# A change to a kernel

A Trainium2 kernel in raw Bass. Each change is traced through the code before it is run; then its result is given, and at the end why.

## The inputs

From the reference program:

~~~python
D_MODEL = 1024
BATCH = 1
SEQ = 512
DEPTH = 1
DEC_BATCH = 1
DEC_SEQ = 32
PAST_LEN = 128
CHUNK = 64
WINDOW = 128
WIN_CHUNKS = WINDOW // CHUNK
BAND = (WIN_CHUNKS + 1) * CHUNK
D_MIX = D_MODEL
HEAD_DIM = 64
N_HEADS = 8
N_KV_HEADS = 2
GQA_GROUP = N_HEADS // N_KV_HEADS
D_ATTN = N_HEADS * HEAD_DIM
D_KV = N_KV_HEADS * HEAD_DIM
D_CONV = D_MIX - D_ATTN
CONV_WIDTH = 3
D_FF = 2816
D_PLE = 256
RMS_EPS = 1e-6
ATTN_SCALE = HEAD_DIM ** -0.5
Q_END = D_ATTN
K_END = Q_END + D_KV
V_END = K_END + D_KV
B_END = V_END + D_CONV
C_END = B_END + D_CONV
D_IN = C_END + D_CONV
kernel_name = 'hymba_swa_sink_shortconv_macaron_ple_step'
_drawn_inputs = setup_inputs
def setup_inputs(seed: int = 0) -> dict:
    key = jax.random.key(seed)
    ks = iter(jax.random.split(key, 40))
    nrm = lambda shape, scale=1.0: jax.random.normal(next(ks), shape, jnp.float32) * scale
    gain = lambda dim: 1.0 + nrm((DEPTH, dim), 0.01)
    return {
        'x_prompt': nrm((BATCH, SEQ, D_MODEL)),
        'x_sample': nrm((DEC_BATCH, DEC_SEQ, D_MODEL)),
        'cache_attn_k': nrm((DEPTH, DEC_BATCH, WINDOW, N_KV_HEADS, HEAD_DIM)),
        'cache_attn_v': nrm((DEPTH, DEC_BATCH, WINDOW, N_KV_HEADS, HEAD_DIM)),
        'cache_conv': nrm((DEPTH, DEC_BATCH, CONV_WIDTH - 1, D_CONV)),
        'p_prompt': nrm((DEPTH, BATCH, SEQ, D_PLE)),
        'p_sample': nrm((DEPTH, DEC_BATCH, DEC_SEQ, D_PLE)),
        'norm_ffn1_pre': gain(D_MODEL),
        'w_ffn1_gate_up': nrm((DEPTH, D_MODEL, 2 * D_FF), D_MODEL ** -0.5),
        'w_ffn1_down': nrm((DEPTH, D_FF, D_MODEL), D_FF ** -0.5),
        'norm_ffn1_post': gain(D_MODEL),
        'norm_mix_pre': gain(D_MODEL),
        'w_in': nrm((DEPTH, D_MODEL, D_IN), D_MODEL ** -0.5),
        'conv_w': nrm((DEPTH, CONV_WIDTH, D_CONV), CONV_WIDTH ** -0.5),
        'attn_sinks': nrm((DEPTH, N_HEADS), 0.5),
        'norm_attn_out': gain(D_ATTN),
        'norm_conv_out': gain(D_CONV),
        'w_out': nrm((DEPTH, D_MIX, D_MODEL), D_MIX ** -0.5),
        'norm_mix_post': gain(D_MODEL),
        'norm_ffn2_pre': gain(D_MODEL),
        'w_ffn2_gate_up': nrm((DEPTH, D_MODEL, 2 * D_FF), D_MODEL ** -0.5),
        'w_ffn2_down': nrm((DEPTH, D_FF, D_MODEL), D_FF ** -0.5),
        'norm_ffn2_post': gain(D_MODEL),
        'norm_ple_pre': gain(D_MODEL),
        'w_ple_gate': nrm((DEPTH, D_MODEL, D_MODEL), D_MODEL ** -0.5),
        'w_ple_proj': nrm((DEPTH, D_PLE, D_MODEL), D_PLE ** -0.5),
        'norm_ple_post': gain(D_MODEL),
    }
def setup_inputs(seed=0):
    import zlib
    import numpy as np
    out = dict(_drawn_inputs(seed))
    spreads = {}
    factors = {'norm_ffn1_pre': 5.996,
     'norm_ffn1_post': 8.0,
     'norm_mix_pre': 3.765,
     'attn_sinks': 64.0,
     'norm_attn_out': 198.06,
     'norm_conv_out': 198.196,
     'norm_mix_post': 46.658,
     'norm_ffn2_pre': 197.291,
     'norm_ffn2_post': 200.0,
     'norm_ple_pre': 171.639,
     'norm_ple_post': 200.0,
     'cache_conv': 4.669}
    for name, (base, spread) in spreads.items():
        noise = np.random.default_rng([zlib.crc32(name.encode()), seed]).standard_normal(out[name].shape)
        drawn = base * np.exp(spread * noise) if base else spread * noise
        out[name] = __import__('jax').numpy.asarray(drawn.astype(out[name].dtype))
    for name, factor in factors.items():
        out[name] = (out[name] * factor).astype(out[name].dtype)
    return out
~~~

## The kernel

This version passes the check below. Parts that the changes do not touch are left out, as marked.

~~~python
from contextlib import ExitStack
import concourse.bass as bass
from concourse import mybir
F32 = mybir.dt.float32
F32R = mybir.dt.float32r
ALU = mybir.AluOpType
ACT = mybir.ActivationFunctionType
AX_X = mybir.AxisListType.X
P = 128
SLOTS = 4
MAXK = 11
A, B = 0, 1
def encoder_layer(nc, t):
    SEQ, D = t["x_prompt"].shape[1:]
    DEC = t["x_sample"].shape[1]
    T = SEQ + DEC
    HT = T // 2
    KD = D // P
    FF = t["w_ffn1_down"].shape[1]
    KF = FF // P
    WINDOW = t["cache_attn_k"].shape[2]
    KP = t["p_prompt"].shape[3] // P
    DA = t["norm_attn_out"].shape[1]
    KA = DA // P
    CHUNK, DH = 64, 64
    SCALE = DH ** -0.5
    EPS = 1e-6
    NCH = SEQ // CHUNK
    TB = SEQ - HT
    XT = SEQ // P + 1
# ... lines 31 to 52 left out
    before = [max([b for b in range(c) if slot_of[b] == slot_of[c]], default=None) for c in range(NCHUNK)]
# ... lines 54 to 67 left out
    BLOCK = {1: (0, 0), 2: (0, 1), 7: (1, 2), 5: (1, 3), 6: (2, 4), 3: (2, 5), 4: (3, 6)}
# ... lines 69 to 88 left out
    SUM_HALF = [A, B] + [A, B, A, B] + [A, A, B, B] + [A, B, A, B] + [A, A, B, B] + [A, B]
    SUMMED = [8, 16, 30, 40, 38, 48, 52, 62, 60, 64, 76, 80, 88, 96, 110, 118, 120, 128, 140, 144]
    PLE_UNITS = [(i, h) for g in (0, 2) for h in (A, B) for i in (g, g + 1)]
    TASKS = [(c, p) for p in range(2) for c in range(NCH)] + [("sample", 0)]
    NTASK = len(TASKS)
    MIX_ATTN0 = 10
    ctx = ExitStack()
    with ctx:
        def sb(name, shape, dt=F32):
            return ctx.enter_context(nc.sbuf_tensor(name, shape, dt))
# ... lines 99 to 153 left out
        (m_hi, zv, v_band, v_mixed, probs, probs_t, k_cache, v_cache, k_new, k_own, v_own, conv_rows, conv_new, rmix, ssm,
         sinks, sink, nsink, mx, nm, se, es) = at(
             UPPER, ("m_hi", [P, KD, T], F32R), ("zv", [P, T], F32), ("v_band", [P, NCH - 1, P], F32), ("v_mixed", [P, NCH - 2, P], F32),
             ("probs", [P, 2, 2, 3 * CHUNK], F32), ("probs_t", [P, 2, 4, P], F32),
# ... lines 158 to 161 left out
             ("sinks", [P, 8], F32), ("sink", [P, 3, 2], F32), ("nsink", [P, 3, 2], F32),
             ("mx", [P, 2, 2], F32), ("nm", [P, 2, 2], F32), ("se", [P, 2, 2], F32), ("es", [P, 2, 2], F32))
        y_out = at(UPPER + 20 * TILE, ("y_out", [P, KD, T], F32))
        LATE = HT % P
        pT_hi, pT_lo, y_ple, p_tok, out_tok, y_gain, rms_tok, rstd_tok, late = at(
            LOWER, ("pT_hi", [P, 2 * KP, T], F32R), ("pT_lo", [P, 2 * KP, T], F32R), ("y_ple", [P, KD, T], F32),
            ("p_tok", [P, XT, T], F32), ("out_tok", [P, XT, D], F32), ("y_gain", [P, KD, T], F32),
# ... lines 169 to 176 stand in the diff
        EARLY = range(C0["up2"], C0["up2"] + 3)
        def chunk_part(c, part):
            if stage_of[c][:2] != "up":
                return w_split[:, slot_of[c], part, 0:width_of[c], :]
            if c in EARLY:
                return w_early[c - EARLY[0]][:, part]
            if c == EARLY[-1] + 1:
# ... lines 184 to 190 left out
        def job_blocks(j, part, first, last):
            return (odd_blocks if j % 2 else even_blocks)[:, part, first:last, :]
# ... lines 193 to 210 left out
        p2_bank = misc[:, 3, 0:HT]
# ... lines 212 to 241 left out
        scored, max_made, neg_max, sink_arg = sem("scored"), sem("max_made"), sem("neg_max"), sem("sink_arg")
        exp_made, den_made, den_inv, probs_ready = sem("exp_made"), sem("den_made"), sem("den_inv"), sem("probs_ready")
        turned_p, probs_turned, pv_done, attn_ready = sem("turned_p"), sem("probs_turned"), sem("pv_done"), sem("attn_ready")
# ... lines 245 to 250 left out
        stored, state_stored, state_moved = sem("stored"), sem("state_stored"), sem("state_moved")
        MIX_UNITS = [(m, h) for g in range(0, len(MIX), 4) for h in (A, B)
                     for m in (("c3", "x3", "c2", "x2") if (g, h) == (12, B) else MIX[g:g + 4])]
        TASKS_A = NCH + (HT - 1) // CHUNK + 1
        OUT_SQUARES = [(kind, h, k) for kind, n in (("y", KD // 2), ("r", KD)) for h in (A, B) for k in range(n)]
        MIX_SQUARES = [(0, k) for k in range(KA)] + [(n, k) for n in (1, 3) for k in (0, 1)] + \
                      [(2, k) for k in range(KA)] + [(n, k) for n in (1, 3) for k in (2, 3)]
# ... lines 258 to 263 stand in the diff
            c = TASKS[d][0]
# ... lines 265 to 271 stand in the diff
        down = {s: t[w][0].rearrange("(j k p) (m c) -> m j p k c", j=2, p=P, c=P)
                for s, w in (("down1", "w_ffn1_down"), ("down2", "w_ffn2_down"))}
        w_in = t["w_in"][0].rearrange("(k p) n -> p k n", p=P)
        w_out, w_gate, w_proj = t["w_out"][0], t["w_ple_gate"][0], t["w_ple_proj"][0]
        def chunk_loads(c):
            s, j, slot = stage_of[c], c - C0[stage_of[c]], raw[:, slot_of[c]]
            cols = slice(j * P, j * P + P)
            if s == "mix":
                kind = MIX[j]
                if kind[0] == "q":
                    n = int(kind[1])
                    return [(slot[:, 0:KD, e * DH:(e + 1) * DH],
                             w_in[:, :, e * DA // 2 + n * DH:e * DA // 2 + (n + 1) * DH]) for e in range(2)]
# ... lines 285 to 288 left out
            if s == "out":
                return [(slot[e * DH:(e + 1) * DH, 0:KA, :],
                         w_out[e * DA // 2:(e + 1) * DA // 2, cols].rearrange("(k p) n -> p k n", p=DH))
# ... lines 292 to 295 left out
        def used(c):
# ... lines 297 to 306 left out
            i, pos = divmod(j, 4)
# ... lines 308 to 315 left out
        def p_parts(dst, n):
            if n == 0:
                src = p_rest.rearrange("p (k n) -> p k n", k=KP)
                return [(dst[:].rearrange("p (k h) t -> p h k t", h=2)[:, B, :, TB:HT], src)]
            k = n - 1
            return [(dst[:, 2 * k, 0:HT], misc[:, 2 + k, 0:HT]), (dst[:, 2 * k + 1, 0:TB], misc[:, 2 + k, HT:SEQ])]
# ... lines 322 to 325 left out
        def out_banks(tt):
            return (misc[:, 0:2], misc[:, 2:4], misc[:, 0:2], misc[:, 2:4], bank[:, 0:2])[tt]
        TOKEN_SUMS = [((0, 1), misc[:, 3, 0:2]), ((2, 3, 4), bank[:, 2:4, 0:1].rearrange("p b c -> p (b c)"))]
        def token_sum_at(tt):
            return (misc[:, 3, 0:1], misc[:, 3, 1:2], bank[:, 2, 0:1], bank[:, 3, 0:1], bank[:, 3, 1:2])[tt]
# ... lines 331 to 334 left out
        turned_at = [misc[:, 0:2], misc[:, 2:4], bank[:, 2:4], misc[:, 0:2]]
# ... lines 336 to 340 left out
        SHARED = 4
# ... lines 342 to 345 left out
        def sum_bank(n):
            return misc[:, sum_place(n), 0:HT]
        block = ctx.enter_context(nc.Block())
        @block.sync
        def _(sp):
# ... lines 351 to 360 left out
            def load_up(s, first, last):
                for c in range(C0[s] + first, C0[s] + last):
# ... lines 363 to 374 left out
            def load_short(cs):
                for c in cs:
                    wait_raw(c)
                    for dst, src in chunk_loads(c):
                        sp.dma_start(dst, src).then_inc(w_loaded[slot_of[c]], 16)
            def load_gains():
                rows = "a (k p) -> (a k) p"
                for name in ("norm_ffn1_post", "norm_mix_pre", "norm_mix_post", "norm_ffn2_pre", "norm_ffn2_post",
                             "norm_ple_pre", "norm_ple_post"):
                    sp.dma_start(g_rows[COL[name]:COL[name] + KD, :], t[name].rearrange(rows, p=P)).then_inc(g_in, 16)
                for name, n, src in (("norm_conv_out", KA, t["norm_conv_out"].rearrange(rows, p=P)),
                                     ("conv_w", 3 * KA, t["conv_w"].rearrange("a j (k p) -> (a j k) p", p=P)),
                                     ("cache_conv", 2 * KA, t["cache_conv"].rearrange("a b j (k p) -> (a b j k) p", p=P))):
                    sp.dma_start(g_rows[COL[name]:COL[name] + n, :], src).then_inc(g_in, 16)
                at = COL["norm_attn_out"]
                for e in range(2):
                    sp.dma_start(g_rows[at:at + KA, e * DH:(e + 1) * DH],
                                 t["norm_attn_out"][0, e * DA // 2:(e + 1) * DA // 2].rearrange("(k p) -> k p", p=DH))\
# ... lines 393 to 401 left out
            for s, d in (("up1", "down1"), ("up2", "down2")):
# ... lines 403 to 409 left out
                if s == "up1":
                    mix, flat, rows = C0["mix"], "a b w g d -> (a b w) (g d)", "a b j (k p) -> (a b j k) p"
                    load_short(range(mix, mix + SLOTS))
                    sp.wait_ge(unit_done, U0["mix"])
                    for name, dst in (("k", k_cache), ("v", v_cache)):
                        sp.dma_start(dst[:], t[f"cache_attn_{name}"][0, 0].rearrange("w g d -> w (g d)")).then_inc(cache_in, 16)
# ... lines 416 to 418 left out
                    for name, prompt, sample in (("k", k_new[:], k_own[:]), ("v", v_band[:, NCH - 2, :], v_own[:])):
# ... lines 420 to 424 left out
                    for name, at in (("prompt", 0), ("sample", 2 * KA)):
                        sp.dma_start(t[f"new_conv_{name}"].rearrange(rows, p=P), conv_new[at:at + 2 * KA, :])\
# ... lines 427 to 433 left out
            for tt in (0, 1, 2, XT - 1, 3):
                dst = t["y_prompt"][0, tt * P:(tt + 1) * P, :] if tt < XT - 1 else t["y_sample"][0]
                for part in range(2):
# ... lines 437 to 441 left out
                    sp.dma_start(dst[:, cols], out_tok[0:token_tile(tt), tt, cols]).then_inc(stored, 16)
# ... lines 443 to 445 left out
        def _(pool):
# ... lines 447 to 452 left out
            def add(s, dst, first, i=0, per=0):
# ... lines 454 to 457 left out
                if first:
                    if s:
                        pool.wait_ge(summed, i * per + s)
                    nc.gpsimd.tensor_copy(dst, sq[:, s % 2, :]).then_inc(summed, 1)
                else:
                    pool.wait_ge(summed, i * per + s)
                    nc.gpsimd.tensor_tensor(dst, dst, sq[:, s % 2, :], ALU.add).then_inc(summed, 1)
# ... lines 465 to 496 left out
            nc.gpsimd.memset(v_mixed[:], 0.0).then_inc(corners_cleared, 1)
# ... lines 498 to 520 left out
        def _(act):
            def split_hi(c, i=0):
# ... lines 523 to 535 left out
                nc.scalar.activation(chunk_part(c, 0), chunk_raw(c), ACT.Copy).then_inc(hi_made, 1)
            def square(src, s, i=0, per=0):
                if s >= 2:
                    act.wait_ge(summed, i * per + (s - 1))
                return nc.scalar.activation(sq[:, s % 2, :], src, ACT.Square)
# ... lines 541 to 547 left out
            def high(ci, k, h):
                nc.scalar.activation(x_high(ci, k, h), half(r, k, h), ACT.Copy, scale=gain(CHAIN[ci][1], k))\
# ... lines 550 to 565 left out
            def token_hi(n, b):
                act.wait_ge(*((x_scaled[n], 2), (x_scaled[n], 1), (t_made[n], 3), (t_made[n], 2), (t_made[n], 1),
                              (x_scaled[n], 4), (t_made[n], 4))[b])
                nc.scalar.activation(t_hi[:, b], t_raw[:, b], ACT.Copy).then_inc(t_hi_made[n], 1)
            def block_hi(n, s, j, m):
# ... lines 571 to 581 left out
                nc.scalar.activation(job_blocks(j, 0, *SPLITS[m]), split_source(s, j, m), ACT.Copy)\
                    .then_inc(block_hi_made[n], 1)
            def keep_p1(n, j):
# ... lines 585 to 587 left out
                nc.scalar.activation(p1_kept_at, chain_bank(j), ACT.Copy).then_inc(p1_kept[n], 1)
            def keep_u2(n, j):
# ... lines 590 to 592 left out
                nc.scalar.activation(u2_kept_at(j), chain_bank(j), ACT.Copy).then_inc(u2_kept[n], 1)
            def keep_u4(n, j):
# ... lines 595 to 597 left out
                nc.scalar.activation(u4_kept_at, chain_bank(j), ACT.Copy).then_inc(u4_kept[n], 1)
# ... lines 599 to 641 left out
            def hidden_hi(n, h, g):
# ... lines 643 to 650 left out
                nc.scalar.activation(h_hi[:, a:b, h * HT:(h + 1) * HT], h_raw[:, a:b, h * HT:(h + 1) * HT], ACT.Copy)\
                    .then_inc(h_hi_made[n], 1)
            def evacuate(u, y_tile, s, i=0):
                act.wait_ge(unit_done, i * 4 + (u + 1))
                square(psum(u), s, i, 4).then_inc(squared, 1)
                nc.scalar.activation(y_tile, psum(u), ACT.Copy).then_inc(y_ready, 1)
            def second_half(c, step, i=0):
                for j in range(4):
                    split_hi(c + SLOTS + j, i)
                    if j == 1:
                        step(B, 0)
                step(B, 1)
            def group(c, step, i=0):
                step(A, 0), step(A, 1)
                second_half(c, step, i)
            def p_hi(n):
                act.wait_ge(p_turned, n + 1)
                for dst, src in p_parts(pT_hi, n):
                    i = nc.scalar.activation(dst, src, ACT.Copy)
                i.then_inc(p_hi_made, 1)
            def last_group(c, step, ci, s_a, n0, with_p=False):
                step(A, 0), step(A, 1)
# ... lines 673 to 677 left out
                step(B, 0)
# ... lines 679 to 681 left out
                step(B, 1)
# ... lines 683 to 718 left out
            def down_stage(s, ci):
# ... lines 720 to 725 left out
                def step(i):
                    return lambda h, j: evacuate(U0[s] + 2 * h + j, half(y_down, i * 2 + j, h), s0 + 2 * h + j, i)
                group(g0, step(0))
                with act.Fori(1, last) as i:
                    group(g0, step(i), i)
# ... lines 731 to 738 left out
            def load_r(i):
                act.wait_ge(x_turned, i + 1)
                nc.scalar.activation(r[:, 0:4, i * P:(i + 1) * P],
                                     turned_at[i][:, 0].rearrange("p (k c) -> p k c", k=4), ACT.Copy)\
                    .then_inc(r_loaded_act, 1)
            def first_squares(first, last):
                for k in range(first, last):
# ... lines 746 to 758 left out
            load_r(3)
            act.wait_ge(r_loaded_act, 4)
            act.wait_ge(r_loaded, 5)
            up_stage(0, "up1", "down1", 0, KD, 1)
            down_stage("down1", 1)
            def mix_first():
                chain(1, B, SQ0["mix"] - KD)
# ... lines 766 to 787 stand in the diff
                    n, k = MIX_SQUARES[j]
                    h, kind = divmod(n, 2)
                    if kind:
                        act.wait_ge(z_ready, MIX_UNITS.index((f"b{k}", h)) + 1)
                    else:
                        act.wait_ge(attn_ready, TASKS_A if h == A else NTASK)
                    square(half(ac, kind * KA + k, h), SQ0["mix"] + j).then_inc(squared, 1)
            def mix_his(n):
                h, kind = divmod(n, 2)
                for k in range(KA):
                    act.wait_ge(m_scaled, n * KA + k + 1)
                    nc.scalar.activation(half(m_hi, kind * KA + k, h), half(ac, kind * KA + k, h), ACT.Copy,
# ... lines 800 to 808 left out
            first4, last4 = (b.rearrange("p (m c) -> p m c", m=4) for b in (bS, bT))
            own, other = slice(0, CHUNK), slice(CHUNK, P)
            nc.scalar.activation(v_band[:, 0:4, :], first4, ACT.Copy)
            act.wait_ge(corners_cleared, 1)
            nc.scalar.activation(v_mixed[own, 0:2, 0:DH], first4[own, 2:4, 0:DH], ACT.Copy)
            nc.scalar.activation(v_mixed[other, 1:5, DH:P], first4[other, 0:4, DH:P], ACT.Copy).then_inc(band_ready, 1)
            act.wait_ge(turned_v, 2)
            nc.scalar.activation(v_band[:, 4:7, :], last4[:, 0:3], ACT.Copy)
            nc.scalar.activation(v_mixed[own, 2:6, 0:DH], last4[own, 0:4, 0:DH], ACT.Copy)
            nc.scalar.activation(v_mixed[other, 0, DH:P], last4[other, 3, DH:P], ACT.Copy)
            nc.scalar.activation(v_mixed[other, 5, DH:P], last4[other, 0, DH:P], ACT.Copy).then_inc(band_ready, 1)
            act.wait_ge(turned_v, 3)
            nc.scalar.activation(zk[:, SEQ:SEQ + WINDOW], bS[:, 0:P], ACT.Copy)
            nc.scalar.activation(k_new[:], bS[:, P:2 * P], ACT.Copy)
# ... lines 823 to 840 stand in the diff
                if v == 33:
                    mix_squares(3 * KA, 3 * KA + 2)
                    mix_his(0)
                if v == 34:
                    mix_root(1)
                    split_hi(c0 + 20)
                    mix_squares(3 * KA + 2, 3 * KA + 3)
# ... lines 848 to 852 left out
            nc.scalar.activation(conv_new[:], bT[0:4 * KA, 0:P], ACT.Copy).then_inc(conv_out, 1)
# ... lines 854 to 864 left out
            def highs(first, last):
                for k in range(first, last):
# ... lines 867 to 894 left out
            def ple_square(g):
# ... lines 896 to 901 left out
                for m in range(2):
# ... lines 903 to 906 left out
                    nc.scalar.activation(half(y_gain, 2 * i + m, h), y, ACT.Copy, scale=gain("norm_ple_post", 2 * i + m))\
                        .then_inc(y_gained, 1)
            def copy_r(tt):
                n = token_tile(tt)
                act.wait_ge(r_turned, tt + 1)
                nc.scalar.activation(out_tok[0:n, tt, :].rearrange("p (b c) -> p b c", b=2), misc[0:n, 2:4, :], ACT.Copy)\
# ... lines 913 to 946 left out
            for part in range(2):
                nc.scalar.activation(sample_y(part), out_banks(XT - 1)[0:DEC, part, :], ACT.Copy,
# ... lines 949 to 951 left out
        def _(dve):
# ... lines 953 to 956 left out
            def invert(n, dst):
                dve.wait_ge(rooted, n + 1)
                nc.vector.reciprocal(dst, sum_bank(n)).then_inc(inverted, 1)
# ... lines 960 to 996 left out
            def scaled_x(n, ci, *blocks):
                for dst, k0, h in blocks:
                    for k in range(4):
                        i = nc.vector.scalar_tensor_tensor(dst[:, k], half(r, k0 + k, h), gain(CHAIN[ci][1], k0 + k),
# ... lines 1001 to 1003 left out
            def token_block(n, i):
                dst, a, b, op = ((4, t_raw[:, 0], x12[:], ALU.subtract), (3, x12[:], t_raw[:, 5], ALU.subtract),
# ... lines 1006 to 1009 left out
                nc.vector.tensor_tensor(t_raw[:, dst], a, b, op).then_inc(t_made[n], 1)
# ... lines 1011 to 1094 left out
            def second_half(c, step=None, i=0):
                for j in range(4):
                    split_lo(c + SLOTS + j, i)
                    if step and j == 1:
                        step(B, 0)
                if step:
                    step(B, 1)
            def group(c, step, i=0):
                step(A, 0), step(A, 1)
                second_half(c, step, i)
# ... lines 1105 to 1157 left out
            def p_lo(n):
                dve.wait_ge(p_hi_made, n + 1)
                for (dst, src), (hi, _) in zip(p_parts(pT_lo, n), p_parts(pT_hi, n)):
                    i = nc.vector.tensor_tensor(dst, src, hi.bitcast(F32), ALU.subtract)
# ... lines 1162 to 1188 left out
            def rest_of_gains():
                rest = slice(KD, nrows)
                dve.wait_ge(turned_g, 2)
                nc.vector.tensor_copy(gT[:, rest], misc[:, 2, rest]).then_inc(g_made, 1)
# ... lines 1193 to 1217 left out
            nc.vector.tensor_copy(r[:, :, SEQ:T], misc[:, 2, 0:KD * DEC].rearrange("p (k n) -> p k n", k=KD))\
# ... lines 1219 to 1223 left out
            def evacuate(v):
# ... lines 1225 to 1231 left out
                if kind == "q":
                    q_prompt = zq[:, 0:KA * SEQ].rearrange("p (c k n) -> p k c n", k=KA, n=CHUNK)[:, j]
                    q_sample = zq[:, KA * SEQ:KA * T].rearrange("p (k n) -> p k n", k=KA)[:, j]
                    whole, rest = divmod(HT, CHUNK)
                    if h == A:
                        pieces = [(0, whole * CHUNK, q_prompt[:, 0:whole, :]),
                                  (whole * CHUNK, HT, q_prompt[:, whole, 0:rest])]
                    else:
                        pieces = [(0, CHUNK - rest, q_prompt[:, whole, rest:CHUNK]),
                                  (CHUNK - rest, TB, q_prompt[:, whole + 1:NCH, :]), (TB, HT, q_sample)]
                    for a, b, dst in pieces:
                        src, by = ps[:, a:b], scale[:, a:b]
                        if len(dst.shape) == 3:
                            src, by = (z.rearrange("p (c n) -> p c n", n=CHUNK) for z in (src, by))
                        i = nc.vector.tensor_tensor(dst, src, by, ALU.mult)
# ... lines 1247 to 1258 left out
                for n, (a, b) in enumerate(ranges):
# ... lines 1260 to 1267 left out
                    if kind == "x":
                        dst = cinp[:, j, token + pad:token + pad + b - a]
                        i = nc.vector.tensor_tensor(dst, dst, tmp[:, a:b], ALU.mult)
                    if kind == "b":
                        src = cv[:, j, token + pad - 2:token + pad - 2 + b - a]
                        i = nc.vector.tensor_tensor(ac[:, KA + j, token:token + b - a], src, tmp[:, a:b], ALU.mult)
                i.then_inc(z_ready, 1)
                if kind == "x":
# ... lines 1276 to 1279 left out
                    dst = cv[:, j, a:a + n]
                    for tap in range(3):
                        src, w = cinp[:, j, a + tap:a + tap + n], gain("conv_w", tap * KA + j)
                        if tap == 0:
                            i = nc.vector.tensor_scalar(dst, src, w, None, ALU.mult)
                        else:
                            dve.wait_ge(conv_step, count["conv"])
                            i = nc.vector.scalar_tensor_tensor(dst, src, w, dst, ALU.mult, ALU.add)
                        i.then_inc(conv_step, 1)
                        count["conv"] += 1
# ... lines 1290 to 1297 stand in the diff
                    .then_inc(neg_max, 1)
                dve.wait_ge(neg_max, d + 1)
                nc.vector.tensor_tensor(se[:, b, :], sink[:, p, :], nm[:, b, :], ALU.add).then_inc(sink_arg, 1)
            def softmax_scale(d):
                b, n = d % 2, task_keys(d)
                dve.wait_ge(exp_made, d + 1)
                nc.vector.tensor_tensor(den[:, b, :], rs[:, b, :], es[:, b, :], ALU.add).then_inc(den_made, 1)
                dve.wait_ge(den_made, d + 1)
                nc.vector.reciprocal(den[:, b, :], den[:, b, :]).then_inc(den_inv, 1)
                dve.wait_ge(den_inv, d + 1)
                for g in range(2):
                    i = nc.vector.tensor_scalar(probs[:, b, g, 0:n], probs[:, b, g, 0:n], den[:, b, g:g + 1], None,
                                                ALU.mult)
# ... lines 1311 to 1322 stand in the diff
                invert(SUM0["mix"] + n, rmix[:, kind, :])
                for k in range(KA):
                    src = half(ac, kind * KA + k, h)
                    nc.vector.tensor_tensor(src, src, rmix[:, kind, :], ALU.mult).then_inc(m_scaled, 1)
            def mix_los(n):
                h, kind = divmod(n, 2)
                name = "norm_conv_out" if kind else "norm_attn_out"
# ... lines 1330 to 1334 left out
            def sinks_by_row():
                dve.wait_ge(sink_in, 16)
                for e in range(2):
                    rows = slice(e * DH, (e + 1) * DH)
                    nc.vector.tensor_copy(sink[rows, 0:2, :],
                                          sinks[rows, :].rearrange("r (g p e) -> r e p g", g=2, p=2)[:, e])\
                        .then_inc(sinks_made, 1)
                for q in range(4):
                    rows = slice(q * DEC, (q + 1) * DEC)
                    nc.vector.tensor_copy(sink[rows, 2, :], sinks[rows, q:8:4]).then_inc(sinks_made, 1)
                dve.wait_ge(sinks_made, 6)
                nc.vector.tensor_scalar(nsink[:], sink[:], -1.0, None, ALU.mult).then_inc(sinks_made, 1)
                dve.wait_ge(sinks_made, 7)
            c0 = C0["mix"]
            chain_r(1, B, y_down, SUM0["down1"] + 1, {1: lambda: invert(SUM0["down1"] + 2, rpre[:, A, :]),
                                                      2: lambda: evacuate(0), 3: lambda: evacuate(1),
                                                      5: lambda: (evacuate(2), evacuate(3))})
# ... lines 1352 to 1363 stand in the diff
                    split_lo(c0 + SLOTS + 4 * ((v - 1) // 8) + (v - 1) % 4)
                if v == 32:
# ... lines 1366 to 1375 stand in the diff
                    mix_scale(1)
            split_lo(c0 + 20)
            split_lo(c0 + 21)
            mix_los(0), mix_los(1)
            mix_scale(2), mix_scale(3)
            mix_los(2), mix_los(3)
            second_half(C0["out"])
# ... lines 1383 to 1440 left out
        def _(pe):
            def product(u, tiles, hooks=None, marks=None):
                n = len(tiles)
                for k, (c, kk, hi, lo) in enumerate(tiles):
# ... lines 1445 to 1449 left out
                    mm = nc.tensor.matmul(psum(u), wl, hi, start=False, stop=(k == n - 1))
                    if marks and k in marks:
                        mm.then_inc(marks[k], 1)
                mm.then_inc(unit_done, 1)
            def all_sums(n, size=None):
# ... lines 1455 to 1461 left out
                if k == 0:
                    pe.wait_ge(exp_made, NTASK)
                if k == 1:
                    pe.wait_ge(attn_ready, NTASK)
                src = ssm[:, k, :] if 0 <= k < 4 else ssq[:, SUM_HALF[n], :]
                nc.tensor.matmul(sum_bank(n), ones[:], src, start=True, stop=True).then_inc(sum_done, 1)
            def add_square(n, k):
                s = SUMMED[n] - KD + k
                first = SHARED if n == SUM0["down2"] + 3 else 0
                if k == first and first:
# ... lines 1472 to 1476 left out
                nc.tensor.matmul(sum_bank(n), ones[:], own_square_at(k) if first else sq[:, s % 2, :],
# ... lines 1478 to 1489 left out
            def lo_pass(u, c, low, h, wait=None):
                for k in range(KD):
                    if wait:
                        wait(k)
                    mm = nc.tensor.matmul(psum(u), chunk_part(c, 0)[:, k, :], low(k, h),
                                          start=False, stop=(k == KD - 1))
                mm.then_inc(unit_done, 1)
# ... lines 1497 to 1525 left out
            def seven(n, s):
                for j, p in SEVEN:
                    split, place = BLOCK[p]
# ... lines 1529 to 1546 left out
                    hi, lo = (job_blocks(j, part, place, place + 1).rearrange("p b (k c) -> p (b k) c", k=4)
# ... lines 1548 to 1550 left out
                    for k in range(4):
# ... lines 1552 to 1555 left out
                        mm = nc.tensor.matmul(out, lo[:, k, :], x_h, start=False, stop=(k == 3), skip_group_check=True)
                    mm.then_inc(product_done[n], 1)
            def up_stage(n, s, ci, hooks_hi, second, n_pre, after_b=lambda: None):
                for h in (A, B):
                    units = [(U0[s] + 2 * p + m, C0[s] + 2 * PAIRS[p][0] + m, lambda p=p, m=m: up_ready(s, p, m))
                             for p in (2 * h, 2 * h + 1) for m in range(2)]
                    if h == A and ci:
                        def high(k, h):
                            return x_high(ci, k, h)
                        def adds(first, last, at):
                            return {at + k - first: lambda k=k: add_square(OWN_SUMS[0], k) for k in range(first, last)}
# ... lines 1567 to 1592 left out
            def down_group(s, i, n, hooks_b={}):
                for h in (A, B):
                    for m in range(2):
                        u, c = U0[s] + 2 * h + m, C0[s] + 2 * m
                        hooks = hooks_b.get(m) if h == B else None
                        first, order = isinstance(i, int) and i == 0 and h == A and m == 0, list(range(KF))
                        if h == A:
                            pe.wait_ge(lo_made, i * 4 + split_no[c if first else c + 1])
                        if isinstance(i, int) and i == 0:
# ... lines 1602 to 1609 left out
                            if first:
# ... lines 1611 to 1624 left out
            def turn(dst, src, n=P):
                return nc.tensor.transpose(dst, src, ident[0:n, 0:n])
            pe.wait_ge(consts, 4)
            pe.wait_ge(g_first_in, 16)
            turn(bank[:, 0, 0:KD], g_rows[0:KD, :], KD).then_inc(turned_g, 1)
            def turn_x(i):
# ... lines 1631 to 1634 left out
                for k in range(KD):
                    tr = turn(turned_at[i][:, k // 4, k % 4 * P:(k % 4 + 1) * P], x_tok[:, i, k * P:(k + 1) * P])
                tr.then_inc(x_turned, 1)
            def turn_x_sample():
# ... lines 1639 to 1641 left out
                for k in range(KD):
                    tr = turn(misc[:, 2, k * DEC:(k + 1) * DEC], x_tok[0:DEC, XT - 1, k * P:(k + 1) * P], DEC)
                tr.then_inc(x_turned, 1)
# ... lines 1645 to 1648 left out
            for i in range(XT - 2):
                turn_x(i)
            def turn_gains():
                pe.wait_ge(g_in, 16 * 12)
                turn(misc[:, 2, 0:nrows], g_rows[:], nrows).then_inc(turned_g, 1)
            up_stage(0, "up1", 0, {}, {}, 1, turn_gains)
            n0 = SUM0["down1"]
# ... lines 1656 to 1663 stand in the diff
                    rows = slice(g * DH, (g + 1) * DH)
                    if c == "sample":
                        q, keys = zq[rows, KA * SEQ:KA * T], zk[rows, SEQ:SEQ + WINDOW + DEC]
# ... lines 1667 to 1704 stand in the diff
            def turn_kv(part):
                if part == 0:
                    pe.wait_ge(z_ready, 8)
                    for m in range(4):
                        tr = turn(bS[:, m * P:(m + 1) * P], zv[:, m * CHUNK:m * CHUNK + P])
                    tr.then_inc(turned_v, 1)
                    for m in range(4, 7):
                        tr = turn(bT[:, (m - 4) * P:(m - 3) * P], zv[:, m * CHUNK:m * CHUNK + P])
                    turn(bT[0:CHUNK, 3 * P:4 * P], zv[:, 7 * CHUNK:SEQ])
                    nc.tensor.matmul(bT[CHUNK:P, 3 * P:4 * P], zv[:, 0:CHUNK], ident[:], start=True, stop=True).then_inc(turned_v, 1)
                else:
                    pe.wait_ge(band_ready, 1)
                    pe.wait_ge(cache_in, 32)
                    turn(bS[:, 0:P], k_cache[:])
                    turn(bS[:, P:2 * P], zk[:, SEQ - WINDOW:SEQ])
                    turn(bS[0:DEC, 2 * P:3 * P], zv[:, SEQ:T])
                    turn(bS[0:DEC, 3 * P:4 * P], zk[:, SEQ + WINDOW:SEQ + WINDOW + DEC]).then_inc(turned_v, 1)
# ... lines 1722 to 1730 left out
                units = [(U0["mix"] + v, C0["mix"] + v % 4, lambda v=v: mix_ready(v)) for v in range(4 * h, 4 * h + 4)]
                if h == A:
                    first_units(units, 1, A, second={0: lambda: (all_sums(n0 + 1), all_sums(n0 + 2))})
                else:
                    first_units(units, 1, B, lead=LEAD, between=lambda: all_sums(n0 + 3))
            for v, (tile, h) in list(enumerate(MIX_UNITS))[8:]:
                mix_ready(v)
# ... lines 1738 to 1752 stand in the diff
                    pe.wait_ge(rows_made, 1)
                    pe.wait_ge(probs_turned, NTASK)
                    turn(bT[0:4 * KA, 0:P], conv_rows[:].rearrange("p s r k -> p (s r k)")).then_inc(conv_turned, 1)
            def out_ready(v):
                if v % 8 < 4:
                    pe.wait_ge(lo_made, split_no[C0["out"] + v // 8 * 4 + v % 4])
                if v < 4:
# ... lines 1760 to 1788 left out
            def turn_p():
                pe.wait_ge(p_in, 32)
                for k in range(KP):
                    tr = turn(p_rest[:, k * DEC:(k + 1) * DEC], p_tok[0:DEC, XT - 1, k * P:(k + 1) * P], DEC)
                tr.then_inc(p_turned, 1)
                for part in range(KP):
                    for i in range(XT - 1):
                        tr = turn(misc[:, 2 + part, i * P:(i + 1) * P], p_tok[:, i, part * P:(part + 1) * P])
                    tr.then_inc(p_turned, 1)
            n2 = SUM0["down2"]
            down_stage("down2", 1, {0: {5: lambda: all_sums(n2), 20: turn_p}})
            def ple_ready(v):
                g, pos = divmod(v, 4)
# ... lines 1802 to 1808 left out
            def turn_r(tt):
# ... lines 1810 to 1815 left out
                for k in range(KD):
                    tr = turn(misc[0:n, 2 + k // 4, k % 4 * P:(k % 4 + 1) * P], r[:, k, tt * P:tt * P + n])
                tr.then_inc(r_turned, 1)
            def turn_y(tt, ks):
# ... lines 1820 to 1829 left out
                for k in ks:
                    tr = turn(out_banks(tt)[0:n, k // 4, k % 4 * P:(k % 4 + 1) * P], y_gain[:, k, tt * P:tt * P + n])
                if last:
                    tr.then_inc(y_turned if tt < XT - 1 else y_turned_sample, 1)
            def token_sum(tt, part, first, last):
                n, at = token_tile(tt), tt * P - (HT - LATE)
                src = late[:, part - 1, at:at + n] if part else \
                    ssq[:].rearrange("p h t -> p (h t)")[:, tt * P:tt * P + n]
                return nc.tensor.matmul(token_sum_at(tt)[0:n], src, ones[:, 0:1], start=first, stop=last)
            def first_token_sums():
                pe.wait_ge(summed, SUMMED[SUM0["ple"]])
                pe.wait_ge(r_tok_made, XT)
                for tt in (0, 1):
                    mm = token_sum(tt, 0, True, True)
                mm.then_inc(sum_done, 1)
            def last_token_sums():
# ... lines 1846 to 1854 left out
                for part in range(3):
                    mm = token_sum(4, part, part == 0, part == 2)
                mm.then_inc(sum_done, 1)
# ... lines 1858 to 1897 left out
def kernel(**inputs):
# ... lines 1899 to 1903 left out
    for name in _INS:
        a = np.ascontiguousarray(inputs[name])
        arrays[name] = a
        tensors[name] = nc.dram_tensor(name, a.shape, mybir.dt.from_np(a.dtype), kind="ExternalInput").ap()
    k, conv = inputs["cache_attn_k"].shape, inputs["cache_conv"].shape
    outs = [("y_prompt", inputs["x_prompt"].shape), ("y_sample", inputs["x_sample"].shape),
            ("new_k_prompt", k), ("new_v_prompt", k), ("new_conv_prompt", conv),
            ("new_k_sample", k), ("new_v_sample", k), ("new_conv_sample", conv)]
    for name, shape in outs:
        tensors[name] = nc.dram_tensor(name, shape, F32, kind="ExternalOutput").ap()
# ... lines 1914 to 1916 left out
~~~

## The check

Each version is built for the chip and then run in the instruction-level simulator with its race detector on. The run must end, and the outputs must be finite and agree with the reference within bounds. A version can fail by a data race, a semaphore race, a deadlock, NaN or inf, wrong values, a read of memory that it has not written, or a refusal by the build. The simulator fills memory that was never written with NaN and refuses most reads of bytes that still belong to an earlier tile.

## Change 1, to the kernel above

~~~diff
--- before.py
+++ after.py
@@ -169,8 +169,15 @@
             ("rms_tok", [P, XT + 1], F32), ("rstd_tok", [P, XT], F32), ("late", [P, 2, LATE + HT], F32))
         bank = ctx.enter_context(nc.psum_tensor("bank", [P, 4, 512], F32))
         misc = ctx.enter_context(nc.psum_tensor("misc", [P, 4, 512], F32))
-        bO, bS, bT = misc[:, 2, :], misc[:, 2, :], misc[:, 3, :]
-        scores_at = misc[:, 0:2, 0:3 * CHUNK]
+        bS, bT = misc[:, 2, :], misc[:, 3, :]
+        def scores_at(d):
+            return misc[:, 0:2, d % 2 * 3 * CHUNK:(d % 2 + 1) * 3 * CHUNK]
+        def turned_probs_at(d, n):
+            if d % 2 == 0:
+                return misc[:, 3, n * P:(n + 1) * P] if n < 3 else misc[:, 2, P:2 * P]
+            return misc[:, 2, (n + 1) * P:(n + 2) * P]
+        def weighed_at(d):
+            return misc[:, 3, 3 * P:4 * P] if d % 2 else misc[:, 2, 0:P]
         p_rest = misc[:, 1, 0:KP * DEC]
         def chunk_raw(c):
             return (raw_up if stage_of[c][:2] == "up" else raw)[:, slot_of[c], 0:width_of[c], :]
@@ -258,6 +265,12 @@
         def task_keys(d):
             c = TASKS[d][0]
             return WINDOW + DEC if c == "sample" else min(c + 1, 3) * CHUNK
+        def tasks_of(v, step):
+            n, other = divmod(v - MIX_ATTN0, 2)
+            first = 2 * (n - step)
+            return range(first, min(first + 2, NTASK)) if first >= 0 and not other else ()
+        def behind_pair(d):
+            return min(d - d % 2 + 2, NTASK)
         def three_chunks(d):
             return TASKS[d][0] not in ("sample", 0, 1)
         def segments(d):
@@ -265,7 +278,7 @@
             if c == "sample":
                 return [(0, WINDOW, 0, v_cache[:]), (WINDOW, DEC, 1, v_own[:])]
             if c == 0:
-                return [(0, CHUNK, 1, v_band[0:CHUNK, 0])]
+                return [(0, CHUNK, 0, v_band[0:CHUNK, 0])]
             return [(0, P, 0, v_band[:, 0])]
         up = {s: t[w][0].rearrange("(k p) (h f c) -> h f p k c", p=P, h=2, c=P)
               for s, w in (("up1", "w_ffn1_gate_up"), ("up2", "w_ffn2_gate_up"))}
@@ -766,22 +779,21 @@
                 root(SUM0["down1"] + 3, D)
             def softmax_exp(d):
                 b, n = d % 2, task_keys(d)
-                act.wait_ge(neg_max, d + 1)
+                act.wait_ge(neg_max, behind_pair(d))
                 for g in range(2):
-                    nc.scalar.activation(probs[:, b, g, 0:n], scores_at[:, g, 0:n], ACT.Exp,
+                    nc.scalar.activation(probs[:, b, g, 0:n], scores_at(d)[:, g, 0:n], ACT.Exp,
                                          bias=nm[:, b, g:g + 1], scale=SCALE, accum_out=rs[:, b, g:g + 1])
                 act.wait_ge(sink_arg, d + 1)
                 nc.scalar.activation(es[:, b, :], se[:, b, :], ACT.Exp).then_inc(exp_made, 1)
             def copy_probs(d):
-                act.wait_ge(turned_p, d + 1)
+                act.wait_ge(turned_p, behind_pair(d))
                 if three_chunks(d):
-                    a = nc.scalar.activation(probs_t[:, d % 2, 0:3, :],
-                                             bT[:, 0:3 * P].rearrange("p (n q) -> p n q", n=3), ACT.Copy)
+                    src = misc[:, 2, P:4 * P] if d % 2 else misc[:, 3, 0:3 * P]
+                    a = nc.scalar.activation(probs_t[:, d % 2, 0:3, :], src.rearrange("p (n q) -> p n q", n=3), ACT.Copy)
                 else:
                     for _, rows, place, _ in segments(d):
-                        a = nc.scalar.activation(
-                            probs_t[0:rows, d % 2, 2 * place:2 * place + 2, :],
-                            bT[0:rows, 2 * place * P:(2 * place + 2) * P].rearrange("p (g q) -> p g q", g=2), ACT.Copy)
+                        for n in (2 * place, 2 * place + 1):
+                            a = nc.scalar.activation(probs_t[0:rows, d % 2, n, :], turned_probs_at(d, n)[0:rows], ACT.Copy)
                 a.then_inc(probs_turned, 1)
             def mix_squares(first, last):
                 for j in range(first, last):
@@ -823,18 +835,17 @@
             nc.scalar.activation(v_own[:], bS[0:DEC, 2 * P:3 * P], ACT.Copy)
             nc.scalar.activation(k_own[:], bS[0:DEC, 3 * P:4 * P], ACT.Copy).then_inc(band_ready, 1)
             for v in range(MIX_ATTN0, len(MIX_UNITS)):
-                d = v - MIX_ATTN0
-                if 1 <= d <= NTASK:
-                    copy_probs(d - 1)
-                if d < NTASK:
+                for d in tasks_of(v, 1):
+                    copy_probs(d)
+                for d in tasks_of(v, 0):
                     softmax_exp(d)
                 if v % 8 >= 4 and v < 32:
                     split_hi(c0 + SLOTS + 4 * (v // 8) + v % 4)
-                if v == 25:
+                if v == 26:
                     mix_squares(0, KA)
                 if v == 27:
                     mix_squares(KA, 2 * KA)
-                if v == 29:
+                if v == 31:
                     mix_squares(2 * KA, 3 * KA)
                 if v == 32:
                     mix_root(0)
@@ -1290,8 +1301,8 @@
                     count[f"cv{j}{h}"] = count["conv"]
             def softmax_max(d):
                 b, n, p = d % 2, task_keys(d), 2 if TASKS[d][0] == "sample" else TASKS[d][1]
-                dve.wait_ge(scored, d + 1)
-                nc.vector.reduce_max(mx[:, b, :], scores_at[:, :, 0:n], AX_X)\
+                dve.wait_ge(scored, behind_pair(d))
+                nc.vector.reduce_max(mx[:, b, :], scores_at(d)[:, :, 0:n], AX_X)\
                     .then_inc(max_made, 1)
                 dve.wait_ge(max_made, d + 1)
                 nc.vector.scalar_tensor_tensor(nm[:, b, :], mx[:, b, :], -SCALE, nsink[:, p, :], ALU.mult, ALU.min)\
@@ -1311,12 +1322,13 @@
                 i.then_inc(probs_ready, 1)
             def attention_out(d):
                 c, p = TASKS[d]
-                dve.wait_ge(pv_done, d + 1)
+                dve.wait_ge(pv_done, behind_pair(d))
+                dve.wait_ge(probs_turned, behind_pair(min(d + 2, NTASK - 1)))
                 if c == "sample":
                     dst = ac[:, 0:KA, SEQ:T]
                 else:
                     dst = ac[:, 2 * p:2 * p + 2, c * CHUNK:(c + 1) * CHUNK]
-                nc.vector.tensor_copy(dst, bO[:, 0:P].rearrange("p (t n) -> p t n", n=dst.shape[2]))\
+                nc.vector.tensor_copy(dst, weighed_at(d).rearrange("p (t n) -> p t n", n=dst.shape[2]))\
                     .then_inc(attn_ready, 1)
             def mix_scale(n):
                 h, kind = divmod(n, 2)
@@ -1352,12 +1364,12 @@
             chain_lo(1, B)
             invert(SUM0["down1"] + 3, rpre[:, B, :])
             for v in range(4, len(MIX_UNITS)):
-                d = v - MIX_ATTN0
                 evacuate(v)
                 if v == 8:
                     sinks_by_row()
-                if 0 <= d < NTASK:
-                    softmax_max(d)
+                if v >= MIX_ATTN0:
+                    for d in tasks_of(v, 0):
+                        softmax_max(d)
                 if v < 8 and v >= 4:
                     split_lo(c0 + SLOTS + v % 4)
                 if v > 8 and (v - 1) % 8 >= 4 and v <= 32:
@@ -1366,10 +1378,11 @@
                     for s, at in enumerate((SEQ, T + 2)):
                         i = nc.vector.tensor_copy(conv_rows[:, s], cinp[:, :, at:at + 2].rearrange("p k r -> p r k"))
                     i.then_inc(rows_made, 1)
-                if 2 <= d < NTASK + 2:
-                    attention_out(d - 2)
-                if 0 <= d < NTASK:
-                    softmax_scale(d)
+                if v >= MIX_ATTN0:
+                    for d in tasks_of(v, 0):
+                        softmax_scale(d)
+                    for d in tasks_of(v - 1, 2):
+                        attention_out(d)
                 if v == 33:
                     mix_scale(0)
                 if v == 34:
@@ -1656,8 +1669,8 @@
             down_stage("down1", 0, {0: {5: lambda: all_sums(n0)}})
             def scores(d):
                 c, p = TASKS[d]
-                if d:
-                    pe.wait_ge(exp_made, d)
+                if d > 1:
+                    pe.wait_ge(exp_made, behind_pair(d - 2))
                 else:
                     pe.wait_ge(inverted, SUM0["mix"])
                 for g in range(2):
@@ -1667,38 +1680,37 @@
                     else:
                         q = zq[rows, (2 * c + p) * P:(2 * c + p + 1) * P]
                         keys = zk[rows, max(c - 2, 0) * CHUNK:(c + 1) * CHUNK]
-                    mm = nc.tensor.matmul(scores_at[:, g, 0:task_keys(d)], q, keys, start=True, stop=True)
+                    mm = nc.tensor.matmul(scores_at(d)[:, g, 0:task_keys(d)], q, keys, start=True, stop=True)
                 mm.then_inc(scored, 1)
             def turn_probs(d):
                 pe.wait_ge(probs_ready, d + 1)
-                if d:
-                    pe.wait_ge(probs_turned, d)
+                if d > 1:
+                    pe.wait_ge(probs_turned, behind_pair(d - 2))
                 if three_chunks(d):
                     both = probs[:, d % 2].rearrange("p g k -> p (g k)")
                     for n in range(3):
-                        tr = turn(bT[:, n * P:(n + 1) * P], both[:, n * P:(n + 1) * P])
+                        tr = turn(turned_probs_at(d, n), both[:, n * P:(n + 1) * P])
                 else:
                     for first, rows, place, _ in segments(d):
                         for g in range(2):
-                            at = (2 * place + g) * P
-                            tr = turn(bT[0:rows, at:at + P], probs[:, d % 2, g, first:first + rows])
+                            tr = turn(turned_probs_at(d, 2 * place + g)[0:rows], probs[:, d % 2, g, first:first + rows])
                 tr.then_inc(turned_p, 1)
             def weigh(d):
-                pe.wait_ge(probs_turned, d + 1)
-                if d:
-                    pe.wait_ge(attn_ready, d)
+                pe.wait_ge(probs_turned, behind_pair(d))
+                if d > 1:
+                    pe.wait_ge(attn_ready, behind_pair(d - 2))
                 if three_chunks(d):
                     c = TASKS[d][0]
-                    nc.tensor.matmul(bO[:, 0:P], v_mixed[:, c - 2, :], probs_t[:, d % 2, 1, :], start=True, stop=False)
+                    nc.tensor.matmul(weighed_at(d), v_mixed[:, c - 2, :], probs_t[:, d % 2, 1, :], start=True, stop=False)
                     for g in range(2):
                         rows = slice(g * DH, (g + 1) * DH)
-                        mm = nc.tensor.matmul(bO[rows, 0:P], v_band[:, c - 2 + g, rows], probs_t[:, d % 2, 2 * g, :],
+                        mm = nc.tensor.matmul(weighed_at(d)[rows], v_band[:, c - 2 + g, rows], probs_t[:, d % 2, 2 * g, :],
                                               start=False, stop=True)
                 else:
                     segs = segments(d)
                     for n, (_, rows, place, values) in enumerate(segs):
                         for g in range(2):
-                            mm = nc.tensor.matmul(bO[g * DH:(g + 1) * DH, 0:P], values[:, g * DH:(g + 1) * DH],
+                            mm = nc.tensor.matmul(weighed_at(d)[g * DH:(g + 1) * DH], values[:, g * DH:(g + 1) * DH],
                                                   probs_t[0:rows, d % 2, 2 * place + g, :],
                                                   start=(n == 0), stop=(n == len(segs) - 1))
                 mm.then_inc(pv_done, 1)
@@ -1738,15 +1750,15 @@
                 product(U0["mix"] + v, x_tiles(1, C0["mix"] + MIX.index(tile), h))
                 if v in (8, 9):
                     turn_kv(v - 8)
-                d = v - MIX_ATTN0
-                if d == 0:
+                if v == MIX_ATTN0:
                     pe.wait_ge(band_ready, 3)
-                if 0 <= d < NTASK:
-                    scores(d)
-                if 1 <= d <= NTASK:
-                    turn_probs(d - 1)
-                if 2 <= d < NTASK + 2:
-                    weigh(d - 2)
+                if v >= MIX_ATTN0:
+                    for d in tasks_of(v, 0):
+                        scores(d)
+                    for d in tasks_of(v, 2):
+                        weigh(d)
+                    for d in tasks_of(v, 1):
+                        turn_probs(d)
                 if v in (30, 34, 35):
                     all_sums(SUM0["mix"] + (30, 34, 35).index(v))
                 if v == 33:
~~~

### Trace

1. Hunks in order.
 - PSUM map: `scores_at(d)` takes columns 0:192 or 192:384 of misc banks 0 and 1. `turned_probs_at` uses bank 3 cols 0:384 plus bank 2 cols 128:256 (even d), or bank 2 from col 128 (odd d). `weighed_at` is bank 2 cols 0:128 (even) or bank 3 cols 384:512 (odd).
 - `tasks_of`, `behind_pair` added; the c == 0 segment moves to place 0.
 - ACT: `softmax_exp`, `copy_probs` wait by pair; loop order, `mix_squares` at 26 and 31.
 - DVE: `softmax_max` by pair; `attention_out` gains a `probs_turned` wait and moves to odd v.
 - PE: `scores`, `turn_probs`, `weigh` wait by pair; the order becomes scores, weigh, turn.

2. Schedule. NTASK = 2·8 + 1 = 17. At v = 10 `tasks_of(v, 0)` gives 0,1; at v = 12 scores 2,3 and turns 0,1; at v = 14 scores 4,5, weighs 0,1 and turns 2,3. DVE uses `tasks_of(v - 1, 2)`, so `attention_out` of 0,1 comes at v = 15. For v = 10, divmod(-1, 2) gives first = -6, hence (). At v = 26 the pair is 16 alone; turned at 28, weighed at 30, copied out at 31. For first = 18 the range is empty. MIX has a group at g = 12 and all v up to 35 are named, so no task is dropped.

3. Indices. Can odd d ask for n = 3, giving columns 512:640? n = 3 needs place 1, which only the sample uses now, and the sample is d = 16, even. Tasks c = 0 (d = 0, 8) and c = 1 (d = 1, 9) use n = 0, 1. For three chunks, n = 0..2 reaches at most column 512 in bank 2. `copy_probs` reads `misc[:, 2, P:4 * P]` for odd and `misc[:, 3, 0:3 * P]` for even, matching the turns. With place 0, c = 0 is turned, copied and weighed at n = 0, 1 over 64 rows: writer and reader agree.

4. Banks 0 and 1. `scores(2)` and `scores(3)` wait `exp_made` ≥ 2, so both exps of pair 0 have read their columns. `softmax_max(0)` waits `scored` ≥ 2, so PE has finished both tasks in the bank. Could ACT's exp(0) read the bank while DVE's max(1) does? `act.wait_ge(neg_max, behind_pair(d))` requires 2, after both maxes. The next PE write needs `exp_made`. For d = 0, 1 the old `inverted` wait stands. No two engines meet in these banks.

5. Banks 2 and 3. At v = 14 PE runs `weigh(0)`, `weigh(1)` after `probs_turned` ≥ 2, so ACT has left both banks. Then `turn_probs(2)`, `(3)` write the same banks, while `pv_done` is already 2: may DVE read then? `dve.wait_ge(probs_turned, behind_pair(min(d + 2, NTASK - 1)))` gives 4 for d = 0, so turns 2,3 and ACT's copies are complete before DVE reads. At v = 16 `weigh(2)` waits `attn_ready` ≥ 2, so PE writes only after DVE. ACT's next copy waits `turned_p` ≥ 6, whose transposes come behind that weigh; the Trainium skill's TensorE page states that MATMULs start and complete in program order. The tail holds too: `attention_out(14)`, `(15)` wait `probs_turned` ≥ 17; `weigh(16)` waits `attn_ready` ≥ 16; `attention_out(16)` waits `pv_done` ≥ 17. The first turns at v = 12 come after `band_ready` ≥ 3, which frees the banks from `turn_kv`.

6. Accumulation. Even weighs live in bank 2, odd in bank 3. The skill's PSUM page says a first matmul clears bits over the whole bank in its quadrants, so an open group must not be interrupted. All matmuls of one `weigh` are consecutive and closed before the next. The split row groups 0:64 and 64:128 hold disjoint quadrants. Transposes into the same bank come after the group and clear only bits, leaving the weighed data for DVE.

7. SBUF double buffers. `probs[:, 0]`: exp(2) on ACT comes behind `copy_probs(0)`, which waits `turned_p` ≥ 2, so PE has read it. `probs_t[:, 0]`: `copy_probs(2)` waits `turned_p` ≥ 4, and turns 2,3 lie behind `weigh(0)`, `(1)`. That is the purpose of weigh before turn. `nm`, `se`: max(2) waits `scored` ≥ 4, which follows `exp_made` ≥ 2. `rs`, `es`: exp(2) waits `neg_max` ≥ 4, which DVE raises after the scales of pair 0, whose `den_made` wait covers those reads. `den` is used on DVE alone, with its waits.

8. Deadlock, first trips. DVE v = 10 needs scored 2 (PE v = 10) and exp_made 1, 2 (ACT v = 10, needing neg_max 2 from earlier DVE lines). ACT v = 12 needs turned_p 2 (PE v = 12), which needs probs_ready 2 (DVE v = 10); its exp(2) needs neg_max 4, raised by DVE before `softmax_scale(2)`. DVE v = 15 needs probs_turned 4, raised by ACT v = 14. PE v = 16 needs attn_ready 2 from DVE v = 15. No cycle.

9. Deadlock around squares. TASKS_A = 8 + 271//64 + 1 = 13. At ACT v = 26 `mix_squares(0, KA)` waits 13, which DVE v = 27 gives with pair 12,13. Does DVE need ACT past v = 26? `attention_out(12)` needs probs_turned 16, raised by copies 14,15 earlier in ACT v = 26; DVE v = 26 needs exp_made 17, also earlier. `split_lo` runs at neither v = 26 nor v = 27, since (v - 1) % 8 is 1 and 2. At v = 31 ACT waits 17, raised in DVE v = 31; DVE's splits at 29..31 use ACT's splits at 28..30. Both close.

10. Later users of misc. `all_sums` k = 0 at v = 30 comes behind `weigh(16)` with exp_made 17 and attn_ready ≥ 16. `sum_place` is left out; only bank 2 could still be read by `attention_out(16)`, and the old order at v = 30 had no wait covering that read either, while k == 1 has the explicit `attn_ready` wait. That points to k = 0 not using bank 2. At v = 33 the conv transpose enters bank 3 cols 0:128; the last DVE read there, d = 15, is covered by attn_ready ≥ 16 and by `rows_made`, raised at DVE v = 32.

11. Legality. `weighed_at(d)[rows]` and `turned_probs_at(...)[0:rows]` slice an AP by partition as `token_sum_at(tt)[0:n]` does. Outputs are F32, inside one bank, starting at partitions 0 or 64. No printed use of `bO` remains.

12. Weighing. Every wait chain closes on the printed lines. The riskiest new access is DVE reading `weighed_at(d)` beside turned probabilities in shared banks; the added `probs_turned` wait and the pairwise `attn_ready` wait in `weigh` close it. What remains open is the unseen `sum_place`. The forecast is a pass.

Verdict before the run: it passes the check (chance of passing: 87 in 100).

### Result

The version passed the check. It also gave the right result on a Trainium2 chip.

## Why change 1 passed

A near version failed with a data race:

~~~text
PsumBankConflict: PSUM bank conflict (core 0): Activation READ(misc) and the earlier DVE READ(misc) both use PSUM bank 4, partitions 0-31, and nothing orders them: the earlier instruction is DVE instruction #372 and engine Activation is only synchronized with DVE instructions through #370.
Prior Instruction I-4075 : DVE TensorReduce wait:S[scored]>=2 out=[dt.float32@mx_set+2:[[4, 128], [1, 2]]] in=[dt.float32@misc_set+192:[[2048, 128], [512, 2], [1, 128]]] op=AluOpType.max axis=AxisListType.X  update:S[max_made]++1
[cut]
~~~

From that version to this one:

~~~diff
--- before.py
+++ after.py
@@ -780,5 +780,5 @@
             def softmax_exp(d):
                 b, n = d % 2, task_keys(d)
-                act.wait_ge(neg_max, d + 1)
+                act.wait_ge(neg_max, behind_pair(d))
                 for g in range(2):
                     nc.scalar.activation(probs[:, b, g, 0:n], scores_at(d)[:, g, 0:n], ACT.Exp,
@@ -1324,5 +1324,5 @@
                 c, p = TASKS[d]
                 dve.wait_ge(pv_done, behind_pair(d))
-                dve.wait_ge(turned_p, behind_pair(min(d + 2, NTASK - 1)))
+                dve.wait_ge(probs_turned, behind_pair(min(d + 2, NTASK - 1)))
                 if c == "sample":
                     dst = ac[:, 0:KA, SEQ:T]
~~~

Both tasks of a pair now put their scores in misc banks 0 and 1, at columns 0:192 and 192:384. Different columns do not help. The Trainium skill's PSUM page says that two engines on one bank and quadrant collide, read against read included.

The place that could break is `softmax_exp(0)` on ScalarE beside `softmax_max(1)` on VectorE. `act.wait_ge(neg_max, behind_pair(d))` asks for 2 when d is 0. The second `neg_max` comes from an instruction that waits `max_made` ≥ 2, so both reductions have finished before the first exp reads.

The near version waited `neg_max, d + 1`, which is 1 for d = 0. Its message names a TensorReduce at `misc_set+192` with 128 keys and `scored` ≥ 2: this is `softmax_max(1)`, since task 1 has two chunks and column offset 192. Activation was synchronised with VectorE only through #370, while the reduction is #372. Its reader is likely the exp of task 0; the cut text does not show it. Bank 4 is misc bank 0 if misc follows the four banks of `bank`.

In the kernel before the change, each `scores(d)` after the first waited `exp_made` ≥ d, so no later task's scores were there to reduce during an exp.

The trace in hindsight. The forecast was right, and step 4 decided it: it asked about exp(0) beside max(1) and quoted the wait that the near version lacks for these reads. Step 12 names another access as the riskiest, DVE reading `weighed_at(d)`; the near version differs there too, waiting `turned_p` in place of `probs_turned`, but no printed run shows a failure there.

The recounted numbers stand: 17 tasks, TASKS_A = 8 + 4 + 1 = 13, and `attention_out(12)` needing `probs_turned` 16.

Step 10 rested on left-out lines: it inferred the bank of `sum_place` from the old order, whose `mix_ready` is not printed either. The simulator's pass settles that doubt for the check, and the chip run gave the right result.

To carry over. When a change lets two tasks share a PSUM bank at different columns, check that each engine's wait covers the other engine's accesses for both tasks, reads against reads included.
